# A change to a kernel

A Trainium2 kernel in raw Bass. Each change is traced through the code before it is run; then its result is given, and at the end why.

## The inputs

From the reference program:

~~~python
D_MODEL = 1024
BATCH = 1
SEQ = 512
DEPTH = 2
CTX_LEN = 256
GRID_W = 64
W_BRANCH = 512
N_BRANCH = 3
N_HEADS = 8
N_KV_HEADS = 2
GROUP = N_HEADS // N_KV_HEADS
HEAD_DIM = 64
ROPE_FREQS = HEAD_DIM // 4
ROPE_BASE = 10000.0
Q_BLOCK = 128
ATTN_SCALE = HEAD_DIM ** -0.5
HYENA_ORDER = 2
FILTER_EMB = 33
FILTER_BANDS = (FILTER_EMB - 1) // 2
FILTER_HIDDEN = 64
HYENA_TARGET = 1e-2
FAST_DECAY_PCT = 0.3
SLOW_DECAY_PCT = 1.5
MIN_DECAY = math.log(HYENA_TARGET) / SLOW_DECAY_PCT
MAX_DECAY = math.log(HYENA_TARGET) / FAST_DECAY_PCT
EPS = 1e-6
A_COLS = 4 * W_BRANCH
H_COLS = 4 * W_BRANCH
Q_COLS = N_HEADS * HEAD_DIM
KV_COLS = N_KV_HEADS * HEAD_DIM
H_OFF = A_COLS
C_OFF = H_OFF + H_COLS
K_OFF = C_OFF + Q_COLS
V_OFF = K_OFF + KV_COLS
Z_OFF = V_OFF + KV_COLS
G_OFF = Z_OFF + W_BRANCH
IN_COLS = G_OFF + N_BRANCH * D_MODEL
kernel_name = 'hybrid_conv_hyena_gqa_dit_block'
_drawn_inputs = setup_inputs
def setup_inputs(seed: int = 0) -> dict:
    key = jax.random.key(seed)
    ks = jax.random.split(key, 22)
    f32 = jnp.float32
    nrm = lambda k, shape, s: jax.random.normal(k, shape, f32) * s
    return {
        'x': nrm(ks[0], (BATCH, SEQ, D_MODEL), 1.0),
        'c': nrm(ks[1], (BATCH, D_MODEL), 1.0),
        'ctx': nrm(ks[2], (BATCH, CTX_LEN, D_MODEL), 1.0),
        'c_ctx': nrm(ks[3], (D_MODEL,), 1.0),
        'norm_g': 1.0 + nrm(ks[4], (DEPTH, D_MODEL), 0.02),
        'w_mod': nrm(ks[5], (DEPTH, D_MODEL, 3 * D_MODEL), 0.5 * D_MODEL ** -0.5),
        'b_mod': nrm(ks[6], (DEPTH, 3 * D_MODEL), 0.02),
        'w_in': nrm(ks[7], (DEPTH, D_MODEL, IN_COLS), D_MODEL ** -0.5),
        'conv_a': nrm(ks[8], (DEPTH, 3, W_BRANCH), 3 ** -0.5),
        'conv_h': nrm(ks[9], (DEPTH, 3, 3 * W_BRANCH), 3 ** -0.5),
        'filt_w1': nrm(ks[10], (DEPTH, FILTER_EMB, FILTER_HIDDEN), FILTER_EMB ** -0.5),
        'filt_b1': nrm(ks[11], (DEPTH, FILTER_HIDDEN), 0.02),
        'filt_w2': nrm(ks[12], (DEPTH, FILTER_HIDDEN, FILTER_HIDDEN), FILTER_HIDDEN ** -0.5),
        'filt_b2': nrm(ks[13], (DEPTH, FILTER_HIDDEN), 0.02),
        'filt_w3': nrm(ks[14], (DEPTH, FILTER_HIDDEN, HYENA_ORDER * 2 * W_BRANCH), FILTER_HIDDEN ** -0.5),
        'filt_b3': nrm(ks[15], (DEPTH, HYENA_ORDER * 2 * W_BRANCH), 0.02),
        'filt_freq': 1.0 + nrm(ks[16], (DEPTH, 2, FILTER_HIDDEN), 0.1),
        'hyena_bias': nrm(ks[17], (DEPTH, HYENA_ORDER, W_BRANCH), 0.5),
        'q_norm_g': 1.0 + nrm(ks[18], (DEPTH, HEAD_DIM), 0.02),
        'k_norm_g': 1.0 + nrm(ks[19], (DEPTH, HEAD_DIM), 0.02),
        'w_branch': nrm(ks[20], (DEPTH, N_BRANCH, W_BRANCH, D_MODEL), W_BRANCH ** -0.5),
        'w_out': nrm(ks[21], (DEPTH, D_MODEL, D_MODEL), D_MODEL ** -0.5),
    }
def setup_inputs(seed=0):
    import zlib
    import numpy as np
    out = dict(_drawn_inputs(seed))
    spreads = {}
    factors = {'ctx': 8.0,
     'c_ctx': 3.853,
     'norm_g': 7.014,
     'b_mod': 3.115,
     'filt_w1': 3.404,
     'filt_b1': 8.0,
     'filt_w2': 3.196,
     'filt_b2': 8.0,
     'filt_w3': 3.877,
     'filt_b3': 59.463,
     'filt_freq': 8.0,
     'q_norm_g': 64.0,
     'k_norm_g': 64.0}
    for name, (base, spread) in spreads.items():
        noise = np.random.default_rng([zlib.crc32(name.encode()), seed]).standard_normal(out[name].shape)
        drawn = base * np.exp(spread * noise) if base else spread * noise
        out[name] = __import__('jax').numpy.asarray(drawn.astype(out[name].dtype))
    for name, factor in factors.items():
        out[name] = (out[name] * factor).astype(out[name].dtype)
    return out
~~~

## The kernel

This version passes the check below. Parts that the changes do not touch are left out, as marked.

~~~python
import concourse.bass as bass
from concourse import mybir
from contextlib import ExitStack, contextmanager
D = 1024
KD = D // 128
SEQ, CTX = 512, 256
DEPTH = 2
WB = 512
CB = WB // 128
NH, NKV, HD = 8, 2, 64
FEMB, FHID = 33, 64
EPS = 1e-6
# ... lines 13 to 15 left out
U_H, U_A, U_Q, U_E, U_G, U_O = 2 * 18, 4 * 8 + 4, 12, 8 * 3, 8 * 6, 16
U_QKV = U_H + U_A
U_FIRST = U_QKV + U_Q
U_GATES = U_FIRST + U_E
E_EARLY = 3
U_LAYER = U_GATES + U_G + U_O
# ... lines 22 to 36 left out
def build(nc, d_stream, d_mod, d_cc, d_x, d_ctx, d_vec, d_fw1, d_fw2, d_w3, d_feats, d_dec, d_tab, d_rope,
# ... lines 38 to 42 left out
    def at(name, shape, kb, dt=f32):
        return nc.alloc_sbuf_tensor_at(name, shape, dt, offset=BASE + int(kb * K))
# ... lines 45 to 66 left out
    kx = at("kx", [128, SEQ + CTX], 47)
    vx = at("vx", [128, SEQ + CTX], 50)
    ya_hi = [at(f"ya_hi{n}", [128, SEQ], kb, f32r) for n, kb in enumerate((12, 14, 16, 147))]
    h_hi = at("h_hi", [128, KD, SEQ], 53, f32r)
    h_lo = at("h_lo", [128, KD, SEQ], 69, f32r)
# ... lines 72 to 79 left out
    traw = at("traw", [128, 4096], 191)
    feats = at("feats", [FEMB, SEQ], 85)
    arg = at("arg", [FHID, SEQ], 87)
    turn = at("turn", [FHID, SEQ], 89)
    h1 = at("h1", [FHID, SEQ], 91)
    fw1 = at("fw1", [FEMB, FHID], 93)
    fw2 = at("fw2", [FHID, FHID], 93.5)
    xb = at("xb", [128, KD, SEQ], 125)
# ... lines 88 to 95 stand in the diff
    x12 = at("x12", [128, 2, CB, SEQ], 109)
    tab_hi = at("tab_hi", [128, 4096], 125, f32r)
    tab_lo = at("tab_lo", [128, 4096], 141, f32r)
    dec = at("dec", [128, 4, WB], 157)
    w3s = at("w3s", [FHID + 1, 2, 512], 165)
# ... lines 101 to 121 left out
    k_hi = at("k_hi", [128, NKV, SEQ + CTX], 125, f32r)
    k_lo = at("k_lo", [128, NKV, SEQ + CTX], 131, f32r)
# ... lines 124 to 129 left out
    pb = at("pb", [128, 2, SEQ + CTX], 181)
    rb = at("rb", [128, 2, 256], 187)
    qraw = at("qraw", [128, 5, SEQ], 157)
    qsq = at("qsq", [128, 5, SEQ], 167)
    rsx = at("rsx", [128, 10 * 4, HD], 167)
    qn = [at(f"qn{m}", [128, SEQ], kb) for m, kb in enumerate((177, 179, 199, 201, 203))]
    qsh = at("qsh", [128, SEQ], 50)
# ... lines 137 to 142 stand in the diff
    tg = at("tg", [128, 2, SEQ], 161)
    ctx = ExitStack()
    with ctx:
        ps = ctx.enter_context(nc.psum_tensor("ps", [128, 8, 512], f32))
        def sem(name):
# ... lines 148 to 167 left out
        class Job:
            def __init__(self, name, layer, who, full, first_unit):
                self.name, self.layer, self.who, self.full, self.u0 = name, layer, who, full, first_unit
                self.L = SEQ if who == 0 else CTX
# ... lines 172 to 174 left out
                self.TW = 2 * self.L * self.L // 128
                self.nk = SEQ + CTX if who == 0 else CTX
                self.k0 = 0 if who == 0 else SEQ
                self.kt = self.nk // 128
                L, T, FT, full = self.L, self.T, self.FT, self.full
                steps, nt = NH * T, 6 if full else 2
                self.total = dict(xin=16 * (layer == 0 or who == 1), sq=8, msq=7, msd=nt - 1, ms=1, nmsd=1, nms=1, rt=1, rs=1, nrt=1, nrs=1, rbc=1, xt=8,  hh=8, hl=8,
                                  qraw=nt, rsx=1, qsq=nt - 1, qn=nt - 1, qbc=nt - 1)
                if full:
                    self.total.update(
                        fil=48, tab=16, dec=16, w3=32, rope=16 * (who == 0), xr=16, stored=16 * KD,
# ... lines 186 to 188 left out
                        yi=4 * FT, fin=4, qr=5 * (who == 0), ksp=12, ksl=12, vt=1, vh=1, vl=1,
                        qk=steps, mx=steps, ex=steps, rd=steps, tp=steps, ph=steps, pl=steps,
                        rt2=steps // 2, rb=steps // 2, pv=steps // 2, oout=steps // 2, yc=1, bh=CB + 2, bl=CB + 2, et=KD, em=KD,
                        sg=2 + 2 * KD, pm=2 + 2 * KD, mg=KD, gh=KD, gl=KD, xo=KD)
                self.prefix = "" if full else f"{name}_"
# ... lines 194 to 200 left out
            def s(self, name):
                assert name in self.total, name
                return sems[self.prefix + name]
            def at(self, name, value):
                return self.s(name), value + self.base[name]
        u = 0
        jobs = []
        for name, layer, who, full in (("c0", 0, 1, True), ("x0", 0, 0, True), ("c1", 1, 1, False), ("x1", 1, 0, True)):
            jobs.append(Job(name, layer, who, full, u))
            u += U_LAYER if full else 4
        N_UNITS = u
        c0, x0, c1, x1_ = jobs
# ... lines 213 to 219 stand in the diff
            return j.u0 + U_H + 8 * r + 2 * min(r, 2) + 2 * f
        def scores_at(j, s, k0, k1):
            b = 2 * (s % 2)
            return ps[:, b:b + 2, :].rearrange("p a c -> p (a c)")[:, k0:k1]
        def first_units(j, s):
            steps = NH * j.T
            weight = [(q + 1) % 2 * (q < steps - 2) if j.who == 0 else int(q < steps - 1) for q in range(steps)]
# ... lines 227 to 254 left out
        def _(sp):
            def unit(src, index, n, i=0, per=0):
                b = n % RAW
                if n >= RAW:
                    sp.wait_ge(s_lo, n - RAW + 1 + i * per)
                sp.dma_start(raw[:, b, :], src[bass.ds(index, 1)].rearrange("o p c -> p (o c)")).then_inc(s_raw[b], 16)
            def segment(src, first, n, count):
                done = 0
                if n == 0:
                    for p in range(LOOP):
                        unit(src, first + p, n + p)
                    done = LOOP
                loops = (count - done) // LOOP
                if loops > 1:
                    with sp.Fori(0, loops, 1) as i:
                        for p in range(LOOP):
                            unit(src, i * LOOP + (first + done + p), n + done + p, i, LOOP)
                    done += loops * LOOP
                for p in range(done, count):
                    unit(src, first + p, n + p)
# ... lines 275 to 280 left out
            for j in jobs:
                if j.full:
                    segment(d_stream[j.layer], 0, j.u0, U_LAYER)
                else:
                    segment(d_stream[j.layer], U_QKV, j.u0, 4)
# ... lines 286 to 288 left out
        def _(pool):
# ... lines 290 to 299 left out
            def source(j):
                return ((d_x, d_ctx), (d_x1, d_ctx1))[j.layer][j.who]
            def start(j):
                L, T, ly, prev = j.L, j.T, j.layer, before[j]
                if prev is not None:
                    pool.wait_ge(*prev.at("mg", KD))
# ... lines 306 to 312 stand in the diff
                pool.dma_start(fw1[:, :], d_fw1[ly]).then_inc(j.s("fil"), 16)
                pool.dma_start(fw2[:, :], d_fw2[ly]).then_inc(j.s("fil"), 16)
                if prev is not None:
# ... lines 316 to 325 stand in the diff
                for r in range(4):
                    for tt in range(T):
                        pool.wait_ge(*j.at("kh", r * T + tt + 1))
                        G.tensor_tensor(kp_lo[:, tt, :], kt[:, tt % 2, :], kp_hi[:, tt, :].bitcast(f32), ALU.subtract).then_inc(j.s("kl"), 1)
                    if r == 1:
                        pool.wait_ge(*j.at("kgen", 2 * T))
                        pool.dma_start(w3s[:, :, :], d_w3[ly, 1]).then_inc(j.s("w3"), 16)
                if j.who == 0:
# ... lines 334 to 336 left out
                if j is x1_:
                    pool.wait_ge(*x0.at("stored", 16 * KD))
                pool.dma_start(xr[:, :, 0:L], source(j)).then_inc(j.s("xr"), 16)
                for nx in after[j]:
                    start(nx)
                dst = d_out if (ly == 1) else (d_x1, d_ctx1)[j.who]
# ... lines 343 to 348 stand in the diff
            def split_hi(n, i=0, per=0):
                n += LEAD
                if n >= N_UNITS:
                    return
                act.wait_ge(s_raw[n % RAW], 16 * (n // RAW + 1) + i * (16 * per // RAW))
                if n >= RING:
                    act.wait_ge(s_used, n - RING + 1 + i * per)
                nc.scalar.activation(w_hi[:, n % RING, :], raw[:, n % RAW, :], ACT.Copy).then_inc(s_hi, 1)
            def used(n, i=0, per=0):
                act.wait_ge(s_used, n + 1 + i * per)
            def square(j, k):
                if j is x1_:
                    act.wait_ge(*x0.at("xo", k + 1))
                else:
                    act.wait_ge(*j.at("xin", 16))
                slots = (2, 4)[j.who]
                if k >= slots:
                    act.wait_ge(*j.at("msq", k - slots + 1))
                nc.scalar.activation(sq_of(j, k), x_of(j)[:, k, 0:j.L], ACT.Square).then_inc(j.s("sq"), 1)
            def sine(j, layer):
                if layer == 1 and before[j] is not None:
                    act.wait_ge(*before[j].at("gl", KD))
                act.wait_ge(*j.at("fa", layer + 1))
                to = h1[:, 0:j.L] if layer == 0 else h2[0:FHID, 0:j.L]
                nc.scalar.activation(to, arg[:, 0:j.L], ACT.Sin).then_inc(j.s("fs"), 1)
            def root(j):
# ... lines 375 to 382 stand in the diff
            def out_of_psum(j, ti, u, raw_rows, squares):
                L = j.L
                for half in range(2):
                    split_hi(u + 2 * ti + half)
                used(u + 2 * ti + 1)
                if ti == 1:
                    nc.scalar.activation(vx[:, j.k0:j.k0 + L], ps[:, 1, 0:L], ACT.Copy).then_inc(j.s("qraw"), 1)
                else:
                    m = 0 if ti == 0 else ti - 1
                    nc.scalar.activation(raw_rows[:, m, 0:L], ps[:, ti, 0:L], ACT.Copy).then_inc(j.s("qraw"), 1)
                    act.wait_ge(*j.at("qraw", ti + 1))
                    nc.scalar.activation(squares[:, m, 0:L], raw_rows[:, m, 0:L], ACT.Square).then_inc(j.s("qsq"), 1)
            def head_roots(j, n, spread_rows):
# ... lines 396 to 398 left out
                nc.scalar.activation(spread_rows[:, 0:n, :], rs[:, 0:n].rearrange("p (a o) -> p a o", o=1)
                                     .to_broadcast([128, n, HD]), ACT.Copy).then_inc(j.s("rsx"), 1)
            act.wait_ge(s_cdma, 32)
            nc.scalar.activation(cs[:, :, :], cc[:, :, :], ACT.Silu).then_inc(s_cs, 1)
            sine(c0, 0)
            sine(c0, 1)
            for k in range(KD):
                square(c0, k)
            root(c0)
            act.wait_ge(s_mused, KD)
            nc.scalar.activation(mrow[:, :, :], ps[0:2, 0:6, :], ACT.Copy).then_inc(s_mrow, 1)
            for n in range(LEAD):
                split_hi(n - LEAD)
            for j in full_jobs:
                L, T, Lh, FT, ly, who = j.L, j.T, j.Lh, j.FT, j.layer, j.who
                for k in range(KD):
# ... lines 415 to 423 stand in the diff
                with act.Fori(0, 2, 1) as i:
                    for ti in range(9):
                        sub = ti // 4
                        for half in range(2):
                            split_hi(j.u0 + 2 * ti + half, i, LOOP)
                        used(j.u0 + 2 * ti + 1, i, LOOP)
                        bank = ps[:, ti % 8, 0:L]
                        if ti == 8:
                            nc.scalar.activation(zs[:, bass.ds(i + 2, 1), 0:L].rearrange("p o l -> p (o l)"), bank, ACT.Silu)\
                              .then_inc(j.s("eva"), 1)
                        elif ti % 4 == 3:
                            nc.scalar.activation(szh[:, 0:L], bank, ACT.Silu).then_inc(j.s("eva"), 1)
# ... lines 436 to 442 stand in the diff
                    head_roots(c1, 2 * c1.T, rsx_c)
                def gated_units(r, f):
                    for half in range(2):
                        split_hi(gated_unit(j, r, f) + half)
                def gated(r, f):
                    n = gated_unit(j, r, f)
                    if f == 4:
                        used(n + 1)
                        nc.scalar.activation(zs[:, r, 0:L], ps[:, 6, 0:L], ACT.Silu).then_inc(j.s("ze"), 1)
                    if f == 0:
                        used(n + 1)
                        if r:
                            act.wait_ge(*j.at("ya", r))
                        nc.scalar.activation(pa[:, 0:L], ps[:, 6, 0:L], ACT.Copy).then_inc(j.s("fva"), 1)
                    if f == 3:
                        used(n + 1)
# ... lines 459 to 464 left out
                def last_modulation(n):
                    if j is not c0 or LMOD_STEPS[n] is None:
# ... lines 467 to 472 left out
                    else:
                        act.wait_ge(s_lmused, KD * (q + 1))
                        nc.scalar.activation(lmrow[:, :, :], ps[0:2, 2:4, :], ACT.Copy).then_inc(s_lmrow, 1)
                if j is c0:
# ... lines 477 to 480 left out
                for r in range(4):
                    for tt in range(T):
                        act.wait_ge(*j.at("kt", r * T + tt + 1))
                        nc.scalar.activation(kp_hi[:, tt, :], kt[:, tt % 2, :], ACT.Copy).then_inc(j.s("kh"), 1)
# ... lines 485 to 492 left out
                    for ft in range(FT):
# ... lines 494 to 496 left out
                        nc.scalar.activation(e_sb[:, :], ps[:, 2 * ft, :], ACT.Copy).then_inc(j.s("ke"), 1)
                    act.wait_ge(*j.at("kf", (r + 1) * FT))
                    for b in range((T + 1) // 2):
                        act.wait_ge(*j.at("ut", r * (T // 2) + b + 1))
                        nc.scalar.activation(u_hi[:, 2 * b:2 * b + 2, :].rearrange("p a c -> p (a c)"), ps[:, 4 + b, :], ACT.Copy)\
                          .then_inc(j.s("uh"), 1)
                    for ft in range(FT):
# ... lines 504 to 507 left out
                        nc.scalar.activation(e_sb[:, :], ps[:, 2 * ft, :], ACT.Copy).then_inc(j.s("ue"), 1)
# ... lines 509 to 517 left out
                        nc.scalar.activation(y_hi[:, :, :, :].rearrange("p a b c -> p (a b c)"),
                                             p1[:, :, :, :].rearrange("p a b c -> p (a b c)"), ACT.Copy).then_inc(j.s("yh"), 1)
# ... lines 520 to 528 left out
                uq = j.u0 + U_QKV
                nm = 5
                for ti in range(6):
                    out_of_psum(j, ti, uq, qraw, qsq)
                    if ti < CB:
                        act.wait_ge(*j.at("ya", ti + 1))
                        nc.scalar.activation(ya_hi[ti][:, 0:L], ya[:, ti, 0:L], ACT.Copy).then_inc(j.s("bh"), 1)
                head_roots(j, 2 * nm * T, rsx)
                def first_branch(e, split=True, tanh=True):
                    d, q = e // 3, e % 3
                    if split:
                        split_hi(j.u0 + U_FIRST + e)
                    if q == 1 and tanh:
                        used(j.u0 + U_FIRST + e)
                        if d:
                            act.wait_ge(*j.at("em", d))
                        nc.scalar.activation(te[:, 0:L], ps[:, 7, 0:L], ACT.Tanh, scale=0.5).then_inc(j.s("et"), 1)
# ... lines 546 to 549 left out
                act.wait_ge(*(j.at("qr", 1) if who == 0 else j.at("qn", 1)))
                for g in range(NKV):
                    rows = slice(64 * g, 64 * g + 64)
                    for half in range(2):
                        nc.scalar.activation(k_hi[64 * half:64 * half + 64, g, 0:j.nk], kx[rows, j.k0:j.k0 + j.nk], ACT.Copy)\
                          .then_inc(j.s("ksp"), 1)
                def queries(m):
                    act.wait_ge(*(j.at("qr", m + 1) if who == 0 else j.at("qn", m + 1)))
                    for e in range(2):
                        rows = slice(64 * e, 64 * e + 64)
                        nc.scalar.activation(q_hl[rows, 2 * (m - 1) + e, 0:L], qn[m][rows, 0:L], ACT.Copy).then_inc(j.s("ksp"), 1)
# ... lines 561 to 564 left out
                nc.scalar.activation(v_hi[:, 0:j.kt, :].rearrange("p a c -> p (a c)"),
                                     ps[:, 0:2, :].rearrange("p a c -> p (a c)")[:, 0:j.nk], ACT.Copy).then_inc(j.s("vh"), 1)
                steps = NH * T
                def exps(s):
# ... lines 569 to 571 left out
                    nc.scalar.activation(pb[:, s % 2, 0:j.nk], scores_at(j, s, 0, j.nk),
                                         ACT.Exp, bias=nmx[:, s:s + 1], scale=SCALE, accum_out=den[:, s:s + 1])\
                      .then_inc(j.s("ex"), 1)
                def hi_of_p(s):
# ... lines 576 to 579 left out
                    nc.scalar.activation(pt_hi[:, grp % 2, 0:j.kt, 128 * q:128 * q + 128],
                                         ps[:, 4:6, :].rearrange("p a c -> p (a c)")[:, 0:j.nk].rearrange("p (a c) -> p a c", c=128),
                                         ACT.Copy).then_inc(j.s("ph"), 1)
                def spread(grp):
# ... lines 584 to 586 left out
                    nc.scalar.activation(rb[:, grp % 2, :], ps[:, 6, 256:512], ACT.Copy).then_inc(j.s("rb"), 1)
# ... lines 588 to 599 left out
                for n, src in enumerate((vb, zs)):
                    if n == 1:
                        act.wait_ge(*j.at("yc", 1))
                    nc.scalar.activation(b_hi[:, n, :, 0:L], src[:, :, 0:L], ACT.Copy).then_inc(j.s("bh"), 1)
                ug = j.u0 + U_GATES
                act.sem_inc(j.s("sg"), 2)
                with act.Fori(0, KD, 1) as i:
                    for n in range(2):
                        for half in range(2):
                            split_hi(ug + 3 * n + half, i, 6)
                        used(ug + 3 * n + 1, i, 6)
# ... lines 611 to 629 stand in the diff
                                root(nx)
                        elif d:
                            square(nx, d - 1)
                        if nx.full and d == 2:
# ... lines 634 to 647 stand in the diff
            V = nc.vector
            def split_lo(n, i=0, per=0):
                n += LEAD
                if n >= N_UNITS:
                    return
# ... lines 653 to 655 left out
            def used(n, i=0, per=0):
                dve.wait_ge(s_used, n + 1 + i * per)
# ... lines 658 to 679 left out
            def norm(j):
                T, w = j.T, j.who
                dve.wait_ge(*j.at("nmsd", 1))
                V.tensor_scalar(nms[:, w, 0:T], ps[:, (5, 7)[w], 0:T], 1.0 / D, EPS, ALU.mult, ALU.add).then_inc(j.s("nms"), 1)
                dve.wait_ge(*j.at("nms", 1))
                rsqrt(T, nrs[:, w], nms[:, w], nnu[:, w], j.at("nrt", 1), j.at("nrs", 1))
            def modulate(j, k):
                L, w, ly = j.L, j.who, j.layer
                if k == 0:
                    dve.wait_ge(*j.at("rbc", 1))
                    if j is not x1_:
                        dve.wait_ge(*j.at("xin", 16))
                if k >= 2:
                    dve.wait_ge(*j.at("hl", k - 1))
                V.scalar_tensor_tensor(out=xt[:, w, k % 2, 0:L], in0=x_of(j)[:, k, 0:L], scalar=gain[:, ly, k, w:w + 1],
                                       in1=ps[:, (4, 7)[w], 0:L], op0=ALU.mult, op1=ALU.mult).then_inc(j.s("xt"), 1)
                if k:
                    modulate_low(j, k - 1)
                if k == KD - 1:
                    modulate_low(j, k)
            def modulate_low(j, k):
                L, w, ly = j.L, j.who, j.layer
# ... lines 702 to 704 left out
            def head_norms(j, n):
                dve.wait_ge(*j.at("msd", 1 if j is c1 else 5))
                V.tensor_scalar(ms[:, 0:n], ps[:, 5 if j is c1 else 6, 0:n], 1.0 / HD, EPS, ALU.mult, ALU.add).then_inc(j.s("ms"), 1)
                dve.wait_ge(*j.at("ms", 1))
                rsqrt(n, rs, ms, nu, j.at("rt", 1), j.at("rs", 1))
            def head_normed(j, m, rows, bank):
                dve.wait_ge(*j.at("qbc", m + 1))
                L = j.L
                dst = kx[:, SEQ:SEQ + L] if (m == 0 and j.who == 1) else qn[m][:, 0:L]
# ... lines 714 to 718 left out
            for layer in range(2):
                arguments(c0, layer)
            chain(V.memset(h2[FHID:FHID + 1, :], 1.0))
            norm(c0)
# ... lines 723 to 732 left out
            for j in full_jobs:
                L, T, Lh, FT, ly, who = j.L, j.T, j.Lh, j.FT, j.layer, j.who
                def col(c, rows=slice(0, 128)):
                    return vec[rows, ly, c:c + 1]
                for k in range(KD):
# ... lines 738 to 744 stand in the diff
                        dve.wait_ge(*before[j].at("stored", 16 * KD))
                    if j is x1_:
                        used(c1.u0 + 3)
                    chain(V.memset(pads[:, :, 0:1], 0.0))
                    chain(V.memset(pads[:, :, L + 1:L + 2], 0.0))
                    dve.sem_inc(j.s("cv"), 1)
                    def short_conv(kind, i, y, last=None):
                        w0, w1, w2 = [vec[:, ly, bass.ds(i + (V_CONV + (3 * kind + t) * CB), 1)] for t in range(3)]
                        row = pads[:, kind]
                        chain(V.tensor_scalar(y, row[:, 0:L], w0, None, ALU.mult))
                        chain(V.scalar_tensor_tensor(out=y, in0=row[:, 1:L + 1], scalar=w1, in1=y, op0=ALU.mult, op1=ALU.add))
                        ins = V.scalar_tensor_tensor(out=y, in0=row[:, 2:L + 2], scalar=w2, in1=y, op0=ALU.mult, op1=ALU.add)
                        if last is None:
# ... lines 758 to 760 left out
                    tw = j.TW // CB
                    with chain.loop(2, 2 * (2 + 2 + 3)) as i:
                        for ti in range(9):
                            sub = ti // 4
                            c = i * 2 + sub
# ... lines 766 to 772 stand in the diff
                                 .then_inc(j.s("tabl"), 1)
                            if ti == 8:
                                continue
                            dve.wait_ge(*j.at("eva", 9 * i + (9 + ti + 1)))
                            if ti % 4 == 0:
# ... lines 778 to 786 left out
                    if j is x1_:
                        head_norms(c1, 2 * c1.T)
                    def gated_units(r, f):
                        for half in range(2):
                            split_lo(gated_unit(j, r, f) + half)
                    def gated(r, f):
                        n = gated_unit(j, r, f)
                        y = ya[:, r, 0:L]
                        if f == 1:
                            used(n + 1)
# ... lines 797 to 803 left out
                        elif f == 2:
                            used(n + 1)
# ... lines 806 to 810 left out
                    def last_modulation(n):
                        if j is not c0 or LMOD_STEPS[n] is None or LMOD_STEPS[n][0] == P:
# ... lines 813 to 823 left out
                    for r in range(4):
# ... lines 825 to 842 left out
                        if j is x1_ and r == 0:
                            head_normed(c1, 0, qraw_c, 4)
# ... lines 845 to 919 left out
                uq = j.u0 + U_QKV
# ... lines 921 to 929 left out
                def first_product(d):
                    used(j.u0 + U_FIRST + 3 * d + 2)
                    dve.wait_ge(*j.at("et", d + 1))
                    V.scalar_tensor_tensor(out=mg[:, d, 0:L], in0=te[:, 0:L], scalar=1.0, in1=ps[:, 7, 0:L], op0=ALU.add, op1=ALU.mult)\
                     .then_inc(j.s("em"), 1)
                def first_branch(e, product=True):
                    split_lo(j.u0 + U_FIRST + e)
# ... lines 937 to 947 left out
                def rope(m):
                    if who == 1:
# ... lines 950 to 965 left out
                if who == 0:
# ... lines 967 to 969 left out
                for g in range(NKV):
                    rows = slice(64 * g, 64 * g + 64)
                    dve.wait_ge(*j.at("ksp", 2 * g + 2))
                    for half in range(2):
                        V.tensor_tensor(k_lo[64 * half:64 * half + 64, g, 0:j.nk], kx[rows, j.k0:j.k0 + j.nk],
# ... lines 975 to 1030 left out
                ug = j.u0 + U_GATES
                dve.sem_inc(j.s("pm"), 2)
                dve.wait_ge(*j.at("bl", CB + 2))
                with chain.loop(KD, 1) as i:
                    row = mg[:, bass.ds(i, 1), 0:L].rearrange("p o l -> p (o l)")
                    for n in range(2):
                        for q in range(3):
                            split_lo(ug + 3 * n + q, i, 6)
                        used(ug + 3 * n + 2, i, 6)
                        dve.wait_ge(*j.at("sg", 2 * i + (n + 3)))
                        V.scalar_tensor_tensor(out=tg[:, n, 0:L], in0=sg[:, n, 0:L], scalar=1.0, in1=ps[:, 4 + n, 0:L], op0=ALU.add, op1=ALU.mult)\
                         .then_inc(j.s("pm"), 1)
                        dve.wait_ge(*j.at("pm", 2 * i + (n + 3)))
                        ins = V.tensor_tensor(row, row, tg[:, n, 0:L], ALU.add)
                        if n == 0:
                            chain(ins)
# ... lines 1047 to 1055 stand in the diff
                    for half in range(2):
                        split_lo(ug + U_G + 2 * d + half)
                    used(ug + U_G + 2 * d + 1)
                    V.scalar_tensor_tensor(out=xr[:, d, 0:L], in0=ps[:, d % 4, 0:L], scalar=modv[:, ly, 2 * KD + d, who:who + 1],
                                           in1=xr[:, d, 0:L], op0=ALU.mult, op1=ALU.add).then_inc(j.s("xo"), 1)
                    for nx in after[j]:
                        if nx.full and d == 1:
                            dve.wait_ge(*j.at("gl", KD))
                            chain(V.memset(h2[FHID:FHID + 1, :], 1.0))
                            arguments(nx, 0)
                        if nx is not x1_ and d == 4:
# ... lines 1067 to 1079 stand in the diff
            def w_ready(n, i=0, per=0):
                pe.wait_ge(s_lo, n + 1 + i * per)
            def unit(n, out, m_hi, m_lo, first, last, i=0, per=0):
                w_ready(n, i, per)
                for k in range(4):
                    hi = w_hi[:, n % RING, 128 * k:128 * k + 128]
                    lo = w_lo[:, n % RING, 128 * k:128 * k + 128]
                    ins = mm3(out, hi, lo, m_hi(k), m_lo(k), first and k == 0, last and k == 3)
                ins.then_inc(s_used, 1)
            def tile(n, out, a_hi, a_lo, i=0, per=0):
                for half in range(2):
                    unit(n + half, out, lambda k: a_hi(4 * half + k), lambda k: a_lo(4 * half + k), half == 0, half == 1, i, per)
# ... lines 1092 to 1098 left out
            def squares(j, k):
                pe.wait_ge(*j.at("sq", k + 1))
                for tt in range(j.T):
                    ins = MM(ps[:, (5, 7)[j.who], tt:tt + 1], sq_of(j, k)[:, 128 * tt:128 * tt + 128], ones[:, 0:1],
                             start=(k == 0 and tt == 0), stop=(k == KD - 1), skip_group_check=True)
                ins.then_inc(j.s("nmsd") if k == KD - 1 else j.s("msq"), 1)
            def norm_rows(j):
                pe.wait_ge(*j.at("nrs", 1))
                for tt in range(j.T):
                    ins = nc.tensor.transpose(ps[:, (4, 7)[j.who], 128 * tt:128 * tt + 128],
                                              nrs[:, j.who, tt:tt + 1].to_broadcast([128, 128]), ident[:, :])
                ins.then_inc(j.s("rbc"), 1)
            def head_squares(j, m, squares, bank):
                pe.wait_ge(*j.at("qsq", m + 1))
                for tt in range(j.T):
                    c = 2 * (m * j.T + tt)
                    ins = MM(ps[:, bank, c:c + 2], squares[:, m, 128 * tt:128 * tt + 128], heads2[:, :], start=True, stop=True)
# ... lines 1116 to 1124 left out
            for k in range(KD):
# ... lines 1126 to 1129 left out
                if k == 3:
                    hidden(c0, 0)
                if k == 6:
                    hidden(c0, 1)
            for k in range(KD):
                squares(c0, k)
            norm_rows(c0)
            pe.wait_ge(*c0.at("fa", 2))
# ... lines 1138 to 1141 left out
            for j in full_jobs:
                L, T, Lh, FT, ly, who = j.L, j.T, j.Lh, j.FT, j.layer, j.who
                H = lambda k: h_hi[:, k, 0:L]
                Hl = lambda k: h_lo[:, k, 0:L]
                if j is x1_:
                    pe.wait_ge(*c1.at("hl", KD))
                    for ti in range(2):
                        tile(c1.u0 + 2 * ti, ps[:, ti, 0:CTX], lambda k: hc_hi[:, k, 0:CTX], lambda k: hc_lo[:, k, 0:CTX])
                    pe.wait_ge(*c1.at("qraw", 2))
                pe.wait_ge(*j.at("fs", 2))
                pe.wait_ge(*j.at("hl", KD // 2))
                if j.full:
                    with pe.Fori(0, 2, 1) as i:
                        for ti in range(9):
                            pe.wait_ge(*j.at("eva", 9 * i + (9, 2, 3, 4, 5, 6, 7, 8, 10)[ti]))
                            for half in range(2):
                                if ti == 0 and half == 1:
                                    pe.wait_ge(*j.at("hl", KD))
                                unit(j.u0 + 2 * ti + half, ps[:, ti % 8, 0:L], lambda k: H(4 * half + k), lambda k: Hl(4 * half + k),
                                     half == 0, half == 1, i, LOOP)
                    pe.wait_ge(*j.at("eva", 9 + 18))
                    if j is x1_:
                        head_squares(c1, 0, qsq_c, 5)
                        pe.wait_ge(*c1.at("ms", 1))
                    def gated(r, f, halves=(0, 1)):
# ... lines 1167 to 1174 left out
                        for half in halves:
                            unit(gated_unit(j, r, f) + half, ps[:, 6 + f % 2, 0:L], lambda k: H(4 * half + k), lambda k: Hl(4 * half + k),
                                 half == 0, half == 1)
                    pe.wait_ge(*j.at("tabl", CB))
                    fwd = lambda t, cs_, tt, ft: t[:, cs_ * T * Lh + tt * Lh + 128 * ft:cs_ * T * Lh + tt * Lh + 128 * ft + 128]
                    inv = lambda t, cs_, ft, par: t[:, j.TW // 2 + (cs_ * FT + ft) * L + par * Lh:j.TW // 2 + (cs_ * FT + ft) * L + par * Lh + Lh]
# ... lines 1181 to 1204 left out
                    def last_modulation(n):
                        if j is not c0 or LMOD_STEPS[n] is None:
# ... lines 1207 to 1224 left out
                    for r in range(4):
# ... lines 1226 to 1235 left out
                        if j is x1_ and r == 0:
                            pe.wait_ge(*c1.at("rsx", 1))
                            head_rows(c1, 0, rsx_c, 4)
                            pe.wait_ge(*c1.at("qn", 1))
# ... lines 1240 to 1277 left out
                uq = j.u0 + U_QKV
                nm = 5
                pe.wait_ge(*j.at("fvd", 2 * CB))
                for ti in range(6):
                    tile(uq + 2 * ti, ps[:, ti, 0:L], H, Hl)
# ... lines 1283 to 1288 left out
                def first_branch(e):
                    d, q = e // 3, e % 3
                    n = j.u0 + U_FIRST + e
                    if q == 2:
                        pe.wait_ge(*j.at("bl", CB))
                        pe.wait_ge(*j.at("et", d + 1))
                        unit(n, ps[:, 7, 0:L], lambda k: ya_hi[k][:, 0:L], lambda k: ya_lo[:, k, 0:L], True, True)
                    else:
                        if d and q == 0:
                            pe.wait_ge(*j.at("em", d))
                        unit(n, ps[:, 7, 0:L], lambda k: H(4 * q + k), lambda k: Hl(4 * q + k), q == 0, q == 1)
# ... lines 1300 to 1371 left out
                ug = j.u0 + U_GATES
                with pe.Fori(0, KD, 1) as i:
                    for n in range(2):
                        pe.wait_ge(*j.at("sg", 2 * i + (n + 1)))
                        tile(ug + 3 * n, ps[:, n, 0:L], H, Hl, i, 6)
                        pe.wait_ge(*j.at("pm", 2 * i + (n + 1)))
# ... lines 1378 to 1394 stand in the diff
                            hidden(nx, 0)
# ... lines 1396 to 1403 stand in the diff
                        elif d >= 2:
                            squares(nx, d - 2)
                if x1_ in after[j]:
                    squares(x1_, KD - 2)
                    squares(x1_, KD - 1)
                    norm_rows(x1_)
def _tables(L):
# ... lines 1411 to 1415 left out
    FT = Lh // 128
# ... lines 1417 to 1435 left out
    tab = np.concatenate([fwd, inv], axis=1).astype(f)
    return (np.ascontiguousarray(feats[order].T), np.ascontiguousarray(dec[order].reshape(T, 128, WB).transpose(1, 0, 2)), tab)
def _rope():
# ... lines 1439 to 1444 left out
    for a in range(2):
        for half in range(2):
            out[0, a, half] = np.cos(ang[a]).T
            out[1, a, half] = np.sin(ang[a]).T * (1 if half else -1)
    out = out.reshape(2, HD, SEQ)
    return np.ascontiguousarray(np.concatenate([out, out], axis=1).transpose(1, 0, 2)).astype(f)
def kernel(x, c, ctx, c_ctx, norm_g, w_mod, b_mod, w_in, conv_a, conv_h, filt_w1, filt_b1, filt_w2, filt_b2, filt_w3, filt_b3,
# ... lines 1452 to 1458 left out
    def tile_units(w, c0):
        t = A(w)[:, c0:c0 + 128].reshape(-1, 4, 128, 128)
# ... lines 1461 to 1466 left out
    for l in range(DEPTH):
        units = []
        for n in range(CB):
            for c0 in (HV, HX1, HX2, HZ):
                units += tile_units(w_in[l], c0 + 128 * n)
            if n % 2 == 1:
                units += tile_units(w_in[l], ZO + 128 * (2 + n // 2))
        for n in range(CB):
            for c0 in (CA, XA, BA, ZA) + ((ZO,) if n < 2 else ()):
                units += tile_units(w_in[l], c0 + 128 * n)
        for c0 in (KO, VO, QO, QO + 128, QO + 256, QO + 384):
            units += tile_units(w_in[l], c0)
# ... lines 1479 to 1504 left out
    tx, tc = _tables(SEQ), _tables(CTX)
# ... lines 1506 to 1515 left out
    ctx1 = nc.dram_tensor("ctx1", (128, KD, CTX), f32).ap()
# ... lines 1517 to 1522 left out
~~~

## The check

Each version is built for the chip and then run in the instruction-level simulator with its race detector on. The run must end, and the outputs must be finite and agree with the reference within bounds. A version can fail by a data race, a semaphore race, a deadlock, NaN or inf, wrong values, a read of memory that it has not written, or a refusal by the build. The simulator fills memory that was never written with NaN and refuses most reads of bytes that still belong to an earlier tile.

## Change 1, to the kernel above

~~~diff
--- before.py
+++ after.py
@@ -88,8 +88,9 @@
     sq_x = at("sq_x", [128, 2, SEQ], 109)
     sq_c = at("sq_c", [128, 4, CTX], 113)
     xt = at("xt", [128, 2, 2, SEQ], 117)
-    hc_hi = at("hc_hi", [128, KD, CTX], 141, f32r)
-    hc_lo = at("hc_lo", [128, KD, CTX], 149, f32r)
+    xb_c = at("xb_c", [128, KD, CTX], 125)
+    hc_hi = at("hc_hi", [128, KD, CTX], 94, f32r)
+    hc_lo = at("hc_lo", [128, KD, CTX], 133, f32r)
     qraw_c = at("qraw_c", [128, 1, CTX], 102)
     qsq_c = at("qsq_c", [128, 1, CTX], 103)
     rsx_c = at("rsx_c", [128, 4, HD], 104)
@@ -137,6 +138,8 @@
     b_hi = at("b_hi", [128, 2, CB, SEQ], 109, f32r)
     b_lo = at("b_lo", [128, 2, CB, SEQ], 125, f32r)
     mg = at("mg", [128, KD, SEQ], 189)
+    mg_hi = at("mg_hi", [128, KD, SEQ], 141, f32r)
+    mg_lo = at("mg_lo", [128, KD, SEQ], 189, f32r)
     te = at("te", [128, SEQ], 205)
     xr = at("xr", [128, KD, SEQ], 173)
     sg = at("sg", [128, 2, SEQ], 157)
@@ -213,7 +216,7 @@
         full_jobs = (c0, x0, x1_)
         before = {c0: None, x0: c0, c1: x0, x1_: x0}
         after = {c0: (x0,), x0: (c1, x1_), x1_: ()}
-        x_of = lambda j: xr if j is x1_ else xb
+        x_of = lambda j: xr if j is x1_ else xb_c if j is c1 else xb
         sq_of = lambda j, k: (sq_x[:, k % 2, :], sq_c[:, k % 4, :])[j.who]
         h_of = lambda j: (hc_hi, hc_lo) if j is c1 else (h_hi, h_lo)
         def gated_unit(j, r, f):
@@ -306,7 +309,7 @@
                 if j is not x1_:
                     if j is c1:
                         pool.wait_ge(*c0.at("stored", 16 * KD))
-                    pool.dma_start(xb[:, :, 0:L], source(j)).then_inc(j.s("xin"), 16)
+                    pool.dma_start(x_of(j)[:, :, 0:L], source(j)).then_inc(j.s("xin"), 16)
                 if not j.full:
                     return
                 pool.dma_start(feats[:, 0:L], d_feats[j.who]).then_inc(j.s("fil"), 16)
@@ -316,10 +319,12 @@
                     pool.wait_ge(*prev.at("gl", KD))
                 else:
                     pool.wait_ge(s_mused, KD)
-                pool.dma_start(traw[:, 0:j.TW], d_tab[j.who]).then_inc(j.s("tab"), 16)
                 pool.dma_start(dec[:, 0:T, :], d_dec[j.who]).then_inc(j.s("dec"), 16)
                 pool.dma_start(w3s[:, :, :], d_w3[ly, 0]).then_inc(j.s("w3"), 16)
+            def tables(j):
+                pool.dma_start(traw[:, 0:j.TW], d_tab[j.who]).then_inc(j.s("tab"), 16)
             start(c0)
+            tables(c0)
             for j in full_jobs:
                 L, T, ly = j.L, j.T, j.layer
                 G = nc.gpsimd
@@ -343,6 +348,9 @@
                 for d in range(KD):
                     pool.wait_ge(*j.at("xo", d + 1))
                     pool.dma_start(dst[:, d, :], xr[:, d, 0:L]).then_inc(j.s("stored"), 16)
+                for nx in after[j]:
+                    if nx.full:
+                        tables(nx)
         @block.scalar
         def _(act):
             chain = Chain(act, s_act)
@@ -375,8 +383,8 @@
                 act.wait_ge(*j.at("nms", 1))
                 nc.scalar.activation(nrs[:, j.who, 0:j.T], nms[:, j.who, 0:j.T], ACT.Sqrt).then_inc(j.s("nrt"), 1)
             def modulate(j, k):
-                if k == 0 and before[j] is not None and j is not c1:
-                    used(before[j].u0 + U_LAYER - 1)
+                if k == 0 and before[j] is not None:
+                    act.wait_ge(*before[j].at("mg", KD))
                 act.wait_ge(*j.at("xt", k + 1))
                 nc.scalar.activation(h_of(j)[0][:, k, 0:j.L], xt[:, j.who, k % 2, 0:j.L], ACT.Identity,
                                      bias=modv[:, j.layer, k, j.who:j.who + 1]).then_inc(j.s("hh"), 1)
@@ -415,9 +423,9 @@
                     if j is x1_ and k == KD // 2:
                         for ti in range(2):
                             out_of_psum(c1, ti, c1.u0, qraw_c, qsq_c)
-                    modulate(j, k)
+                    if j is not x0:
+                        modulate(j, k)
                 act.sem_inc(j.s("eva"), 9)
-                act.wait_ge(*j.at("tab", 16))
                 if before[j] is not None:
                     act.wait_ge(*before[j].at("stored", 16 * KD))
                 tw = j.TW // CB
@@ -436,7 +444,8 @@
                         else:
                             act.wait_ge(*j.at("cv", 6 * i + (3 * sub + 1)))
                             nc.scalar.activation(pads[:, 1 + ti % 4, 1:L + 1], bank, ACT.Copy).then_inc(j.s("eva"), 1)
-                        if ti in (0, 4):
+                        if ti in (2, 6):
+                            act.wait_ge(*j.at("tab", 16))
                             nc.scalar.activation(tab_hi[:, bass.ds(i * (2 * tw) + sub * tw, tw)], traw[:, bass.ds(i * (2 * tw) + sub * tw, tw)],
                                                  ACT.Copy).then_inc(j.s("tabh"), 1)
                 if j is x1_:
@@ -611,19 +620,15 @@
                         act.wait_ge(*j.at("pm", 2 * i + (n + 1)))
                         nc.scalar.activation(sg[:, n, 0:L], ps[:, n, 0:L], ACT.Tanh, scale=0.5).then_inc(j.s("sg"), 1)
                         split_hi(ug + 3 * n + 2, i, 6)
-                for k in range(KD):
-                    act.wait_ge(*j.at("mg", k + 1))
-                    nc.scalar.activation(h_hi[:, k, 0:L], mg[:, k, 0:L], ACT.Copy, scale=0.5).then_inc(j.s("gh"), 1)
-                for nx in after[j]:
-                    if nx is not x1_:
-                        square(nx, 0)
-                        square(nx, 1)
+                    act.wait_ge(*j.at("mg", i + 1))
+                    nc.scalar.activation(mg_hi[:, bass.ds(i, 1), 0:L].rearrange("p o l -> p (o l)"),
+                                         mg[:, bass.ds(i, 1), 0:L].rearrange("p o l -> p (o l)"), ACT.Copy, scale=0.5).then_inc(j.s("gh"), 1)
                 for d in range(KD):
                     for half in range(2):
                         split_hi(ug + U_G + 2 * d + half)
                     for nx in after[j]:
                         if nx is not x1_:
-                            for k in range(2 * d + 2, 2 * d + 4):
+                            for k in range(2 * d, 2 * d + 2):
                                 if k < KD:
                                     square(nx, k)
                             if d == 4:
@@ -634,14 +639,17 @@
                             sine(nx, 0)
                         if nx.full and d == 5:
                             sine(nx, 1)
-                        if nx is c1 and d >= 6:
+                        if nx is not x1_ and d >= 6:
                             for k in ((0, 1), (2, 3, 4))[d - 6]:
-                                modulate(c1, k)
+                                modulate(nx, k)
                 if x1_ in after[j]:
                     square(x1_, KD - 1)
-                    for k in range(5, KD):
-                        modulate(c1, k)
-                    root(x1_)
+                for nx in after[j]:
+                    if nx is not x1_:
+                        for k in range(5, KD):
+                            modulate(nx, k)
+                    else:
+                        root(x1_)
         @block.vector
         def _(dve):
             chain = Chain(dve, s_dve)
@@ -738,7 +746,8 @@
                     if j is x1_ and k == KD // 2:
                         for n in range(4):
                             split_lo(c1.u0 + n)
-                    modulate(j, k)
+                    if j is not x0:
+                        modulate(j, k)
                 if j.full:
                     dve.wait_ge(*j.at("hl", KD))
                     if before[j] is not None:
@@ -766,7 +775,7 @@
                             row_of = lambda a: a[:, bass.ds(c, 1), 0:L].rearrange("p o l -> p (o l)")
                             for half in range(2):
                                 split_lo(j.u0 + 2 * ti + half, i, LOOP)
-                            if ti in (0, 4):
+                            if ti in (2, 6):
                                 dve.wait_ge(*j.at("tabh", i * 2 + (sub + 1)))
                                 part = bass.ds(i * (2 * tw) + sub * tw, tw)
                                 V.tensor_tensor(tab_lo[:, part], traw[:, part], tab_hi[:, part].bitcast(f32), ALU.subtract)\
@@ -1047,9 +1056,9 @@
                         else:
                             ins.then_inc(j.s("mg"), 1)
                             dve.wait_ge(*j.at("mg", i + 1))
-                for k in range(KD):
-                    dve.wait_ge(*j.at("gh", k + 1))
-                    V.scalar_tensor_tensor(out=h_lo[:, k, 0:L], in0=mg[:, k, 0:L], scalar=0.5, in1=h_hi[:, k, 0:L].bitcast(f32),
+                    dve.wait_ge(*j.at("gh", i + 1))
+                    V.scalar_tensor_tensor(out=mg_lo[:, bass.ds(i, 1), 0:L].rearrange("p o l -> p (o l)"), in0=row, scalar=0.5,
+                                           in1=mg_hi[:, bass.ds(i, 1), 0:L].rearrange("p o l -> p (o l)").bitcast(f32),
                                            op0=ALU.mult, op1=ALU.subtract).then_inc(j.s("gl"), 1)
                 dve.wait_ge(*j.at("xr", 16))
                 for d in range(KD):
@@ -1067,13 +1076,15 @@
                             norm(nx)
                         if nx.full and d == 4:
                             arguments(nx, 1)
-                        if nx is c1 and d >= 6:
+                        if nx is not x1_ and d >= 6:
                             for k in ((0, 1), (2, 3, 4))[d - 6]:
-                                modulate(c1, k)
-                if x1_ in after[j]:
-                    for k in range(5, KD):
-                        modulate(c1, k)
-                    norm(x1_)
+                                modulate(nx, k)
+                for nx in after[j]:
+                    if nx is not x1_:
+                        for k in range(5, KD):
+                            modulate(nx, k)
+                    else:
+                        norm(x1_)
         @block.tensor
         def _(pe):
             MM = nc.tensor.matmul
@@ -1378,17 +1389,13 @@
                         pe.wait_ge(*j.at("bl", CB + n + 1))
                         unit(ug + 3 * n + 2, ps[:, 4 + n, 0:L], lambda k: b_hi[:, n, k, 0:L], lambda k: b_lo[:, n, k, 0:L], True, True, i, 6)
                 pe.wait_ge(*j.at("mg", KD))
-                for nx in after[j]:
-                    if nx is not x1_:
-                        squares(nx, 0)
-                        squares(nx, 1)
                 for d in range(KD):
                     if d >= 4:
                         pe.wait_ge(*j.at("xo", d - 3))
                     for half in range(2):
                         if d == 0:
                             pe.wait_ge(*j.at("gl", 4 * half + 4))
-                        unit(ug + U_G + 2 * d + half, ps[:, d % 4, 0:L], lambda k: H(4 * half + k), lambda k: Hl(4 * half + k),
+                        unit(ug + U_G + 2 * d + half, ps[:, d % 4, 0:L], lambda k: mg_hi[:, 4 * half + k, 0:L], lambda k: mg_lo[:, 4 * half + k, 0:L],
                              half == 0, half == 1)
                     for nx in after[j]:
                         if nx.full and d == 0:
@@ -1396,8 +1403,8 @@
                         if nx.full and d == 3:
                             hidden(nx, 1)
                         if nx is not x1_:
-                            for k in range(2 * d, 2 * d + 2):
-                                if d >= 1 and k < KD:
+                            for k in range(2 * d - 2, 2 * d):
+                                if 0 <= k < KD:
                                     squares(nx, k)
                             if d == 5:
                                 norm_rows(nx)
~~~

### Trace

1. Hunks in order.
 - Buffers: `xb_c` 125–133 KiB, `hc_hi` 94–102, `hc_lo` 133–141; new `mg_hi` 141–157 and `mg_lo` 189–205, the latter on `mg`.
 - `x_of`: c1 reads `xb_c`; the pool load follows.
 - Pool: the `traw` load leaves `start` for `tables`, after the `xo` loop.
 - ACT `modulate`: waits for `mg` KD of the job before, c1 included.
 - ACT job start: x0 no longer modulates; the `tab` wait and `tabh` copy move to ti 2 and 6.
 - ACT gates: the high split goes into the loop and writes `mg_hi`; squares shift to 2d, 2d+1; x0 is modulated in c0's tail.
 - DVE: the same moves; the low split writes `mg_lo`.
 - PE: output units read `mg_hi`/`mg_lo`; squares shift to 2d-2, 2d-1.

2. Gates loop, counts. ACT at trip i waits `mg` i+1, then increments `gh`. DVE increments `mg`, waits `gh` i+1, increments `gl`. Trip 0: `mg`=1, `gh`=1, `gl`=1; trip 4: 5, 5, 5; trip 7: 8, 8, 8. These equal the totals of KD. Can ACT's wait starve PE? `mg` i+1 needs unit ug+5+6i, and `split_hi(ug + 3 * n + 2, i, 6)` for n=1 stands before the wait, itself LEAD ahead. DVE's `split_lo` for q=2 also stands before. No cycle.

3. Does `mg_lo` in place destroy `mg` too early? Output and `in0=row` are the same bytes at the same elements, so each element is read before its own write. ACT's read of that row is closed by `dve.wait_ge(*j.at("gh", i + 1))`. DVE's own write of the row is closed by `dve.wait_ge(*j.at("mg", i + 1))`. The new instruction does not use `chain`, so the loop's one chained step stays right. All its tensors are in SBUF, and the outputs are f32r, as a matmul operand was before.

4. `mg_hi` at 141–157 holds `ya_hi[3]` at 147–149 earlier. Its last reader is a `first_branch` unit. `mg` 1 follows `used(ug + 5)`, and the Trainium skill's TensorE page says matmuls complete in program order, so it closes. Against the next `tab_lo` at 141–157: DVE's last `xo` follows `used(ug + U_G + 15)`, so PE is through with `mg_hi`.

5. `h_hi`/`h_lo` of x0 are now written while c0's output units run. Those units no longer read H, and the gates have finished by `act.wait_ge(*before[j].at("mg", KD))`. DVE's low write follows ACT's `hh`. Bank 4, read by x0's modulation, is not among output banks 0–3. `xt` at 117–125 lies on `b_hi`, finished by the same gates. These close.

6. Squares for x0 have two slots. ACT d=0 does 0, 1. At d=1, `square` 2 waits msq 1 and 3 waits msq 2, both given by PE at d=1 after units already split. ACT d=2 does 4, 5 on msq 3, 4 from PE d=2; then `sine(nx, 0)` gives `fs` 1, which PE d=3 needs for `hidden(nx, 1)`. PE d=3 does 4, 5; ACT d=3 does 6, 7 on msq 5, 6. PE d=4 does 6, 7 and gives `nmsd`; DVE d=4 norms; ACT roots; PE d=5 runs `norm_rows`. No cycle. For x0, modulation at d=6 waits `rbc`, available.

7. `traw`, 191–207, overlaps `mg_lo` 189–205. `tables(nx)` follows all eight waits `pool.wait_ge(*j.at("xo", d + 1))`, so all output units have read `mg_lo`. ACT waits `tab` before `traw` at ti 2, and DVE waits `tabh`. x0 and x1_ each get one load. Closed. `dec` at 157–165 overlaps `sg` and `tg`, closed by `gl` KD.

8. `xb_c` and `hc_lo` fill 125–141, over `b_lo`, closed by `mg` KD. x1_'s `tab_hi` writes there after `out_of_psum(c1, ...)` has waited for c1's units. `hc_hi` at 94–102: the full list of buffers there is left out. Writes are after x0's gates, and x1_'s ACT and DVE work after its modulation follows c1's `used`.

9. `mg_lo` has a new lifetime. Formerly 189–205 was free once DVE had read `mg`, that is, at `gl` KD. Now PE reads it in every output unit, d=0 to 7, through `mg_lo[:, 4 * half + k, 0:L]`. Which waits still treat `gl` KD as the end of that area? The pool's `traw` load did and was moved. Two others did not move: ACT's `if layer == 1 and before[j] is not None: act.wait_ge(*before[j].at("gl", KD))` before writing `h2`, and DVE's `dve.wait_ge(*j.at("gl", KD))` before `V.memset(h2[FHID:FHID + 1, :], 1.0)`.

10. Where is `h2`? Its allocation is left out. The old low split read `mg` and `h_hi` and wrote `h_lo`. The `gl` wait stands only for layer 1, which writes `h2`, not for layer 0, which writes `h1`. `h2` cannot lie on `h_hi`/`h_lo`, since both serve the job together with it. So the wait is needed only if `h2` lies on `mg`, 189–205. `h2` must also live beside `traw`, 191–207, which the old `start` loaded in that same tail. What remains is 189–191: exactly 512 fp32, or 2048 bytes, with `xr` ending at 189 and `traw` starting at 191. The placement is inferred, but the printed waits and sizes agree on it.

11. Follow c0 to x0. `mg_lo[:, 0, 0:256]` starts at 189 KiB. DVE at d=1 waits `used` of d=1's units and `gl` KD, then writes row 64 of `h2`. PE at d=2 waits only for its weights before its output units; the `xo` wait begins at d=4 with `xo` d-3. It reads partition 64 of `mg_lo[:, 0]` in unit half 0. Nothing orders that read with the memset. At d=5 ACT's `sine(nx, 1)` writes `h2` partitions 0–63, again unordered with PE's reads at d=5 to 7. Is there a wait from `h2` back to PE's last output unit? `fa` 2 comes from DVE's `arguments(nx, 1)` at d=4, after `used` of d=4 only; units d=5 to 7 are still to read. It does not close. Output columns would also be multiplied by hidden values, but the race is met first.

12. Weighing. Loop counts, squares, tables and x0's early modulation hold. The fault found is the write of `h2` under `gl` KD while `mg_lo` is still being read by PE, first at c0's d=1 memset. It exists on every schedule if `h2` is at 189, which rests on inference because that line is left out. The `hc_hi` area is a lesser unknown. The forecast is a data race.

Verdict before the run: it fails with a data race (chance of passing: 22 in 100).

### Result

The version passed the check.

## Why change 1 passed

A near version failed with a data race:

~~~text
RaceCondition: Single-core race (core 0)
WRITE(traw_96) without proper synchronization with prior op READ(mg_lo_162) which is PE instruction #2439, but this WRITE is only synchronized with PE instructions through #2434. The current op is SDMA packets on SWDGE queue 0 (qPoolDynamic) engines 0,1,2,3,4,5,6,7,8,9,10,11,12,13,14,15 (#13 on engine 0).
Prior Instruction I-10841 :  PE Matmult out=[dt.float32@ps_set:[[4096, 128], [1, 256]]] in=[dt.float32r@mg_lo_162_set+512:[[4096, 128], [1, 256]], dt.float32r@w_hi_50_set+128:[[3072, 128], [1, 128]]] start_tensor_calc=False stop_tensor_calc=False tile_size=(128, 128) tile_position=(0, 0) 
[cut]
~~~

From that version to this one:

~~~diff
--- before.py
+++ after.py
@@ -320,8 +320,10 @@
                 else:
                     pool.wait_ge(s_mused, KD)
-                pool.dma_start(traw[:, 0:j.TW], d_tab[j.who]).then_inc(j.s("tab"), 16)
                 pool.dma_start(dec[:, 0:T, :], d_dec[j.who]).then_inc(j.s("dec"), 16)
                 pool.dma_start(w3s[:, :, :], d_w3[ly, 0]).then_inc(j.s("w3"), 16)
+            def tables(j):
+                pool.dma_start(traw[:, 0:j.TW], d_tab[j.who]).then_inc(j.s("tab"), 16)
             start(c0)
+            tables(c0)
             for j in full_jobs:
                 L, T, ly = j.L, j.T, j.layer
@@ -347,4 +349,7 @@
                     pool.wait_ge(*j.at("xo", d + 1))
                     pool.dma_start(dst[:, d, :], xr[:, d, 0:L]).then_inc(j.s("stored"), 16)
+                for nx in after[j]:
+                    if nx.full:
+                        tables(nx)
         @block.scalar
         def _(act):
@@ -422,5 +427,4 @@
                         modulate(j, k)
                 act.sem_inc(j.s("eva"), 9)
-                act.wait_ge(*j.at("tab", 16))
                 if before[j] is not None:
                     act.wait_ge(*before[j].at("stored", 16 * KD))
@@ -441,5 +445,6 @@
                             act.wait_ge(*j.at("cv", 6 * i + (3 * sub + 1)))
                             nc.scalar.activation(pads[:, 1 + ti % 4, 1:L + 1], bank, ACT.Copy).then_inc(j.s("eva"), 1)
-                        if ti in (0, 4):
+                        if ti in (2, 6):
+                            act.wait_ge(*j.at("tab", 16))
                             nc.scalar.activation(tab_hi[:, bass.ds(i * (2 * tw) + sub * tw, tw)], traw[:, bass.ds(i * (2 * tw) + sub * tw, tw)],
                                                  ACT.Copy).then_inc(j.s("tabh"), 1)
@@ -771,5 +776,5 @@
                             for half in range(2):
                                 split_lo(j.u0 + 2 * ti + half, i, LOOP)
-                            if ti in (0, 4):
+                            if ti in (2, 6):
                                 dve.wait_ge(*j.at("tabh", i * 2 + (sub + 1)))
                                 part = bass.ds(i * (2 * tw) + sub * tw, tw)
~~~

The riskiest place is `mg_lo` at 189, laid over the space of `traw` at 191. PE now reads `mg_lo` in every output unit, so `gl` at KD no longer frees those bytes; it only says that DVE has written them.

The near version still loaded `traw` in `start`, behind that `gl` wait. Its message names the pair: the SWDGE write of `traw` against a PE matmul reading `mg_lo` at element offset 512. That is row k=1, 191 KiB, the first byte of `traw`. The write was ordered with PE only through an earlier instruction.

This version issues `tables(nx)` after the pool has met `pool.wait_ge(*j.at("xo", d + 1))` for all eight d. DVE raises each `xo` only after `used(ug + U_G + 2 * d + 1)`, so every output unit has finished its reads. The rule, from the message and the code: a wait that is to free overlaid bytes must cover their last reader.

The later load stays ahead of its users: ACT waits `j.at("tab", 16)` before the copy at ti 2, and DVE waits `tabh`. The move to ti 2 and 6 affects when the wait occurs; the message shows nothing about it.

On a chip. No chip run of this version is shown, and a pass in the simulator leaves that open.

The trace in hindsight. Step 10 went wrong. It said of `h2`, whose line is not printed, "So the wait is needed only if `h2` lies on `mg`", and deduced 189–191. Steps 11 and 12 built the forecast on that address. The clean run refutes a race there.

The deduction treated a wait as proof of an overlap. The error begins in step 9, which counted both `h2` waits among those that treat `gl` KD as the end of 189–205, though no printed line places `h2` there. Step 10's "only if" is also false: `gl` KD comes after the gates too, so the same wait would cover a buffer that shares bytes with `sg`, `tg`, `b_hi` or `b_lo`. A wait may be stricter than its buffer needs, and the gap search covered only 189–191, not the rest of SBUF.

Step 11 is right that PE's read of `mg_lo[:, 0]` at d=2 is not ordered with the memset, but that is a race only if the two share bytes, which only the inferred address gave. Step 7 had the real risk and closed it with the right line. Step 8 left the `hc_hi` area partly open; the run shows no fault there. The wrong values that step 11 also foresaw rested on the same address and did not occur.

To carry over. When a buffer with a new later reader overlays others, check each load and each engine write into those bytes for a wait or an explicit drain past the last reader, and report a race over the overlay only where printed addresses show overlap, never from a wait alone.
